# A change to a kernel

A Trainium2 kernel in raw Bass. Each change is traced through the code before it is run; then its result is given, and at the end why.

## The inputs

From the reference program:

~~~python
D_MODEL = 1024
BATCH = 1
SEQ = 512
DEPTH = 2
DEC_BATCH = 8
DEC_SEQ = 4
PAST_LEN = 512
PAGE_SIZE = 128
N_EVEN = (DEPTH + 1) // 2
N_ODD = DEPTH // 2
SSM_HEADS = 16
SSM_HEAD_DIM = 64
D_SSM = SSM_HEADS * SSM_HEAD_DIM
SSM_GROUPS = 2
D_STATE = 128
SSD_CONV = 4
SSD_CHUNK = 128
CONV_DIM = D_SSM + 2 * SSM_GROUPS * D_STATE
ATT_HEADS = 16
ATT_HEAD_DIM = 64
D_ATT = ATT_HEADS * ATT_HEAD_DIM
Q_BLOCK = 128
SB_SCALE = ATT_HEAD_DIM ** -0.5
SB_BIAS_INIT = -6.0
_S0 = D_SSM
_S1 = _S0 + CONV_DIM
_S2 = _S1 + SSM_HEADS
_S3 = _S2 + D_ATT
_S4 = _S3 + D_ATT
SPLIT_EVEN = (_S0, _S1, _S2, _S3, _S4)
IN_EVEN = _S4 + D_ATT
D_SC = D_MODEL
SC_WIDTH = 3
N_EXPERT_GROUPS = 4
EXPERTS_PER_GROUP = 8
N_EXPERTS = N_EXPERT_GROUPS * EXPERTS_PER_GROUP
TOP_K = 2
D_EXPERT = 256
RMS_EPS = 1e-6
kernel_name = "hybrid_ssd_stickbreak_shortconv_hmoe_step"
~~~

The reference program's inputs, by name, type and shape:

~~~text
x_prompt: float32 [1, 512, 1024]
x_sample: float32 [8, 4, 1024]
c_prompt: float32 [1, 1024]
c_sample: float32 [8, 1024]
state_ssm: float32 [1, 8, 16, 64, 128]
state_ssd_conv: float32 [1, 8, 3, 1536]
cache_k: float32 [1, 40, 128, 16, 64]
cache_v: float32 [1, 40, 128, 16, 64]
page_table: int32 [8, 4]
state_short_conv: float32 [1, 8, 2, 1024]
ada_w: float32 [2, 1024, 6144]
ada_b: float32 [2, 6144]
ln_mix_g: float32 [2, 1024]
ln_ffn_g: float32 [2, 1024]
mix_w_in: float32 [1, 1024, 5648]
mix_w_out: float32 [1, 2048, 1024]
ssd_conv_w: float32 [1, 4, 1536]
ssd_conv_b: float32 [1, 1536]
ssd_dt_bias: float32 [1, 16]
ssd_a_log: float32 [1, 16]
ssd_d: float32 [1, 16]
ssd_norm_g: float32 [1, 1024]
sb_bias: float32 [1, 16]
sc_w_in: float32 [1, 1024, 3072]
sc_conv_w: float32 [1, 3, 1024]
sc_w_out: float32 [1, 1024, 1024]
moe_w_group: float32 [2, 1024, 4]
moe_b_group: float32 [2, 4]
moe_w_router: float32 [2, 1024, 32]
moe_b_router: float32 [2, 32]
moe_w_gate: float32 [2, 32, 1024, 256]
moe_w_up: float32 [2, 32, 1024, 256]
moe_w_down: float32 [2, 32, 256, 1024]
final_g: float32 [1024]
~~~

## The kernel

This version passes the check below. Parts that the changes do not touch are left out, as marked.

~~~python
from contextlib import ExitStack
import concourse.bass as bass
from concourse import mybir
F32 = mybir.dt.float32
F32R = mybir.dt.float32r
I32 = mybir.dt.int32
ALU = mybir.AluOpType
ACT = mybir.ActivationFunctionType
AX_X = mybir.AxisListType.X
P = 128
D = 1024
KT = D // P
TP = 512
NB, NQ = 8, 4
TS = NB * NQ
# ... lines 16 to 22 left out
XT = 12
# ... lines 24 to 26 left out
CAP = 64
OVB = -(-((2 * T - 1) // CAP) // 4) * 4
# ... lines 29 to 41 left out
class Chain:
    def __init__(self, eng, sem):
        self.eng, self.sem, self.n = eng, sem, 0
# ... lines 45 to 54 left out
class Trunk:
    def __init__(self, nc, ctx, io):
        self.nc, self.ctx, self.io = nc, ctx, io
        self.phase_sems = []
        self.offset = {}
        sb = self.sb
        self.xT = sb("xT", [P, KT, T])
        self.hT = sb("hT", [P, KT, T])
        self.mod = sb("mod", [P, 96, NC9])
        self.small = sb("small", [P, N_SMALL])
        self.ident = sb("ident", [P, P])
        self.ones = sb("ones", [P, P])
        self.neg_ones = sb("neg_ones", [P, P])
        self.neg_tri = sb("neg_tri", [P, P])
        self.tri_le = sb("tri_le", [P, P])
        self.tri_lt = sb("tri_lt", [P, P])
        self.same = sb("same", [TS, TS])
        self.tri_same = sb("tri_same", [TS, TS])
        self.member = sb("member", [TS, NB])
        self.hT_r = self.split_view("hT", [P, KT, T])
        self.acc = self.sb("acc", [P, T])
        self.w_ready = [self.sem(f"w_ready{b}") for b in range(2)]
        self.w_hi = [self.sem(f"w_hi{b}") for b in range(2)]
        self.w_lo = [self.sem(f"w_lo{b}") for b in range(2)]
        self.mm_done = [[self.sem(f"mm_done{b}{t}") for t in range(2)] for b in range(2)]
        self.ps_free = [[self.sem(f"ps_free{b}{t}") for t in range(2)] for b in range(2)]
        self.phase_sems = []
        self.rounds = 0
    def sb(self, name, shape, dt=F32, ctx=None):
        self.offset[name] = -(-self.nc.sbuf_base // 32) * 32
        return (ctx or self.ctx).enter_context(self.nc.sbuf_tensor(name, shape, dt))
# ... lines 86 to 89 left out
    def sem(self, name):
        one = self.nc.alloc_semaphore(name=name)
        self.phase_sems.append(one)
        return one
# ... lines 94 to 104 left out
    nc, io = k.nc, k.io
# ... lines 106 to 156 left out
class Part:
    def __init__(self, w, steps, products, take, scalar_takes_all=False, beside=None):
        self.source = w
        self.w, self.rounds, self.products, self.take = w.rearrange("(k p) n -> p k n", p=P), steps // 2, products, take
        self.scalar_takes_all, self.beside = scalar_takes_all, beside
def feature_products(nc, x_hi, x_lo, kt):
    def products(hi, lo, t, ps):
        for h in range(2):
            cols = slice(h * HALF, (h + 1) * HALF)
            for j in range(kt):
                f = slice(t * P, (t + 1) * P)
                for n, (w, x) in enumerate(((hi, x_hi), (hi, x_lo), (lo, x_hi))):
                    last = nc.tensor.matmul(ps[:, h, 0:HALF], w[:, j, f], x(j)[:, cols],
                                            start=(j == 0 and n == 0), stop=(j == kt - 1 and n == 2))
        return last
    return products
class Slots:
    def __init__(self, k, name, kt, w, ctx, held_at=None):
        self.k = k
        self.aim(w)
        names = [f"{name}_w{b}" for b in range(2)]
        if held_at is None:
            self.raw = [k.sb(n, [P, kt, 256], ctx=ctx) for n in names]
        else:
            k.offset[names[0]] = held_at
            self.raw = [k.nc.alloc_sbuf_tensor_at(names[0], [P, kt, 256], F32, offset=held_at),
                        k.sb(names[1], [P, kt, 256], ctx=ctx)]
        self.lo = [k.split_view(n, [P, kt, 256]) for n in names]
        self.hi = [k.sb(f"{name}_hi{b}", [P, kt, 256], F32R, ctx=ctx) for b in range(2)]
    begin = None
    def aim(self, w):
        self.first, self.ahead = w.rearrange("(k p) n -> p k n", p=P), False
    def load(self, sp):
        for b in range(2):
            sp.dma_start(self.raw[b][:, :, :], self.first[:, :, b * 256:(b + 1) * 256]).then_inc(self.k.w_ready[b], 16)
    def split_first(self, pool):
        k = self.k
        self.ahead = True
        pool.wait_ge(k.w_ready[0], 16 * (k.rounds + 1))
        k.nc.gpsimd.tensor_copy(self.hi[0][:, :, :], self.raw[0][:, :, :]).then_inc(k.w_hi[0], 1)
        pool.wait_ge(k.w_hi[0], k.rounds + 1)
        k.nc.gpsimd.tensor_tensor(self.lo[0][:, :, :], self.raw[0][:, :, :], self.hi[0][:, :, :], ALU.subtract)\
         .then_inc(k.w_lo[0], 1)
        pool.wait_ge(k.w_lo[0], k.rounds + 1)
class HeldSlot:
    def __init__(self, k, w_z, w_x, at):
        self.k = k
        self.w_z, self.first = (w.rearrange("(k p) n -> p k n", p=P) for w in (w_z, w_x))
        view = lambda name, dt, offset: k.nc.alloc_sbuf_tensor_at(name, [P, KT, 256], dt, offset=offset)
        self.raw, self.lo, self.hi = [view("held_w", F32, at)], [view("held_w_r", F32R, at)], [
            view("held_hi", F32R, at + 8192)]
        self.ready, self.upper, self.lower, self.used, self.kept = (
            k.sem("zp_" + n) for n in ("ready", "upper", "lower", "used", "kept"))
    def load(self, sp, n):
        if n:
            sp.wait_ge(self.used, 4 * n)
        if n < 4:
            sp.dma_start(self.raw[0][:, :, :], self.w_z[:, :, n * 256:(n + 1) * 256]).then_inc(self.ready, 16)
        else:
            sp.dma_start(self.raw[0][:, :, :], self.first[:, :, 0:256]).then_inc(self.k.w_ready[0], 16)
    def high(self, act, n):
        k = self.k
        if n < 4:
            act.wait_ge(self.ready, 16 * (n + 1))
            k.nc.scalar.activation(self.hi[0][:, :, :], self.raw[0][:, :, :], ACT.Copy).then_inc(self.upper, 1)
        else:
            act.wait_ge(k.w_ready[0], 16 * (k.rounds + 1))
            k.nc.scalar.activation(self.hi[0][:, :, :], self.raw[0][:, :, :], ACT.Copy).then_inc(k.w_hi[0], 1)
    def low(self, dve, n):
# ... lines 226 to 232 left out
    def products(self, pe, n, ps, h_hi, h_lo):
        nc = self.k.nc
        pe.wait_ge(self.lower, n + 1)
        for t in range(2):
            f = slice(t * P, (t + 1) * P)
            for h in range(2):
                cols = slice(h * HALF, (h + 1) * HALF)
                u = 4 * n + 2 * t + h
                if u >= 2:
                    pe.wait_ge(self.kept, u - 1)
# ... lines 243 to 247 left out
    def keep(self, act, n, ps, zs):
        for t in range(2):
            for h in range(2):
                act.wait_ge(self.used, 4 * n + 2 * t + h + 1)
                self.k.nc.scalar.activation(zs[:, 2 * n + t, h * HALF:(h + 1) * HALF], ps[h][:, 0:HALF], ACT.Copy)\
                    .then_inc(self.kept, 1)
# ... lines 254 to 258 left out
        self.ahead = True
class Begun:
    def __init__(self, k, name):
        self.k, self.stack = k, ExitStack()
        self.ps = [[k.ps(f"{name}_ps{b}{t}", [P, 2, 512], self.stack) for t in range(2)] for b in range(2)]
    def products(self, pe, slots, x_hi, x_lo, low, count):
# ... lines 265 to 268 left out
        for j in range(KT):
            pe.wait_ge(low, count(j))
# ... lines 271 to 280 left out
def phase_project(k, name, kt, parts, slots=None, next_w=None, begun=None):
    nc = k.nc
    base = k.rounds
    with ExitStack() as ctx:
        slots = slots or Slots(k, name, kt, parts[0].source, ctx)
        raw, lo, hi = slots.raw, slots.lo, slots.hi
# ... lines 287 to 311 left out
        with nc.Block() as block:
            @block.sync
            def _(sp):
# ... lines 315 to 318 left out
                for n, part in enumerate(parts):
                    a = 1 if n == 0 else 0
                    if part.rounds - a > 0:
                        with sp.Fori(0, part.rounds - a) as i:
                            for b in range(2):
                                sp.wait_ge(k.mm_done[b][1], i + (firsts[n] + a))
                                sp.dma_start(raw[b][:, :, :], part.w[:, :, bass.ds(i * 512 + (a * 512 + b * 256), 256)])\
                                  .then_inc(k.w_ready[b], 16)
                if next_w is not None:
                    slots.aim(next_w)
                    slots.ahead = True
                    for b in range(2):
                        sp.wait_ge(k.mm_done[b][1], k.rounds)
                        sp.dma_start(raw[b][:, :, :], slots.first[:, :, b * 256:(b + 1) * 256]).then_inc(k.w_ready[b], 16)
# ... lines 333 to 342 left out
            def _(dve):
                def low(b, r):
# ... lines 345 to 364 left out
            def _(act):
                def high(b, r):
                    act.wait_ge(k.w_ready[b], r * 16)
                    nc.scalar.activation(hi[b][:, :, :], raw[b][:, :, :], ACT.Copy).then_inc(k.w_hi[b], 1)
# ... lines 369 to 386 left out
def copies_to(nc, dst, first=0, pad=0):
    def at(tile):
# ... lines 389 to 391 left out
class AdaWeights:
    COLS = 2048
    def __init__(self, k, name, parts, slots, ctx, at=None):
        self.k, self.parts, self.slots = k, parts, slots
        if at is None:
            self.w = k.sb(f"{name}_w", [P, slots, self.COLS], ctx=ctx)
            self.rows = k.sb(f"{name}_rows", [P, 512], ctx=ctx)
        else:
            self.w = k.nc.alloc_sbuf_tensor_at(f"{name}_w", [P, slots, self.COLS], F32, offset=at)
            self.rows = k.nc.alloc_sbuf_tensor_at(f"{name}_rows", [P, 512], F32, offset=at + slots * self.COLS * 4)
        self.ready = [k.sem(f"{name}_ready{j}") for j in range(slots)]
        self.used, self.copied, self.turned, self.out, self.folded = (
            k.sem(f"{name}_{n}") for n in ("used", "copied", "turned", "out", "folded"))
    def load(self, sp, part, j):
        layer, third = self.parts[part]
        slot = (part * KT + j) % self.slots
        sp.dma_start(self.w[:, slot, :], self.k.io["ada_w"][layer][j * P:(j + 1) * P,
                                                                  third * self.COLS:(third + 1) * self.COLS])\
          .then_inc(self.ready[slot], 16)
# ... lines 411 to 441 left out
def phase_start(k, ada, h_hi, slots, begun):
# ... lines 443 to 446 left out
    with ExitStack() as ctx:
# ... lines 448 to 452 left out
        with nc.Block() as block:
# ... lines 454 to 480 left out
            def _(act):
# ... lines 482 to 489 left out
                nc.scalar.activation(ada.rows[:, :], ps, ACT.Copy).then_inc(ada.copied, 1)
                act.wait_ge(k.w_ready[0], 16 * (k.rounds + 1))
                nc.scalar.activation(slots.hi[0][:, :, :], slots.raw[0][:, :, :], ACT.Copy).then_inc(k.w_hi[0], 1)
                for j in range(KT):
                    act.wait_ge(s["scaled"], j + 1)
                    nc.scalar.activation(h_hi[:, j, 0:TP], k.hT[:, j, 0:TP], ACT.Identity,
                                         bias=k.mod[:, shift0 + j, 0:1]).then_inc(s["high"], 1)
                    if j == 1:
                        act.wait_ge(s["samples"], 1)
                        nc.scalar.activation(h_hi[:, 0:KT, TP:T], k.hT[:, :, TP:T], ACT.Copy).then_inc(s["high"], 1)
                act.wait_ge(k.w_ready[1], 16 * (k.rounds + 1))
                nc.scalar.activation(slots.hi[1][:, :, :], slots.raw[1][:, :, :], ACT.Copy).then_inc(k.w_hi[1], 1)
            @block.vector
            def _(dve):
# ... lines 504 to 524 left out
                def low(j):
                    dve.wait_ge(s["high"], j + 1 if j < 2 else j + 2)
                    V.scalar_tensor_tensor(out=k.hT_r[:, j, 0:TP], in0=k.hT[:, j, 0:TP], scalar=k.mod[:, shift0 + j, 0:1],
                                           in1=h_hi[:, j, 0:TP], op0=ALU.add, op1=ALU.subtract).then_inc(s["low"], 1)
# ... lines 529 to 540 left out
                dve.wait_ge(s["high"], 3)
                V.tensor_tensor(k.hT_r[:, :, TP:T], k.hT[:, :, TP:T], h_hi[:, 0:KT, TP:T], ALU.subtract).then_inc(s["low"], 1)
# ... lines 543 to 550 left out
                dve.wait_ge(s["low"], KT + 1)
    slots.ahead = True
def phase_qkv(k, vtok, h_hi, slots, begun):
    nc = k.nc
    def scaled(first, scale):
        at = lambda tile: by_half(k.qk[:, bass.ds(tile + first, 1), :].rearrange("p a t -> p (a t)"))
# ... lines 557 to 576 left out
def phase_attention_prompt(k, vtok, mixT, qn, kn, ada):
# ... lines 578 to 590 left out
    kept, stored = k.sem("qk_kept"), k.sem("kv_stored")
    def at(step):
        return step // 4, 3 - step % 4
    with ExitStack() as ctx:
# ... lines 595 to 615 left out
        with nc.Block() as block:
            @block.sync
            def _(sp):
                stores = [(k.io["kT"], k.kT)] + [(k.io["v"][a:a + m, :], vtok[0:m, i, :])
                                                 for i, (a, m) in enumerate(TOK)]
                for m in range(len(ada.parts) * KT):
                    if m >= ada.slots:
                        sp.wait_ge(ada.used, m - ada.slots + 1)
                        if stores:
                            sp.dma_start(*stores.pop()).then_inc(stored, 16)
                    ada.load(sp, m // KT, m % KT)
                sp.wait_ge(stored, 16 * (1 + TT))
# ... lines 628 to 682 left out
            def _(dve):
# ... lines 684 to 696 left out
                def low(step):
# ... lines 698 to 724 left out
            def _(act):
# ... lines 726 to 747 left out
                nc.scalar.activation(neg_tri_r[:, :], k.neg_tri[:, :], ACT.Copy).then_inc(s["signs"], 1)
                nc.scalar.activation(neg_ones_r[:, :], k.neg_ones[:, :], ACT.Copy).then_inc(s["signs"], 1)
# ... lines 750 to 756 left out
                for dst, src in ((qn, k.qT), (kn, k.kT)):
                    nc.scalar.activation(dst[:, :, :, :], src[:, :, TP:T].rearrange("p k (b q) -> p k b q", q=NQ),
                                         ACT.Copy).then_inc(kept, 1)
                act.wait_ge(kept, 2)
# ... lines 761 to 776 left out
def phase_attention_sample(k, mixT, qn, kn, zs, h_hi, held):
# ... lines 778 to 791 left out
    with ExitStack() as ctx:
# ... lines 793 to 816 left out
        with nc.Block() as block:
# ... lines 818 to 1000 left out
            def _(act):
# ... lines 1002 to 1022 left out
                for t in range(ROUNDS):
# ... lines 1024 to 1030 left out
                    nc.scalar.activation(wT[:, t % 2, :, :], tr_ps[:, :, :], ACT.Copy).then_inc(s["wt"], 1)
# ... lines 1032 to 1037 left out
def phase_ssd_project(k, xc, zs, dt_tok, h_hi, held):
    nc, io = k.nc, k.io
    loaded, kept_done, stored, own_d, mult, conv, sample = (
        k.sem("cv_" + n) for n in ("loaded", "kept", "stored", "own_d", "mult", "conv", "sample"))
# ... lines 1042 to 1045 left out
    with ExitStack() as ctx:
        held.second(ctx)
        raw = k.sb("cv_raw", [P, XT, 3 + T], ctx=ctx)
        raw_s = k.sb("cv_raws", [P, XT, NB, 3 + NQ], ctx=ctx)
        tmp = k.sb("cv_tmp", [P, XT, NB, NQ], ctx=ctx)
        kept = k.sb("cv_kept", [P, XT, 3 + TS], ctx=ctx)
# ... lines 1052 to 1060 left out
        def begin(sp):
            sp.dma_start(held.raw[1][:, :, :], held.first[:, :, 256:512]).then_inc(k.w_ready[1], 16)
# ... lines 1063 to 1097 left out
        def silu(act, step):
            act.wait_ge(conv, 6 * (step + 1))
            for i in (2 * step, 2 * step + 1):
                nc.scalar.activation(xc[:, i, 0:TP], xc[:, i, 0:TP], ACT.Silu, bias=k.col("conv_b", i)).then_inc(act_done, 1)
        def conv_scalar(act, step):
            if step:
                first_tap(act, step - 1)
            if step < 4:
                for i in (2 * step, 2 * step + 1):
                    nc.scalar.activation(zs[:, i, :], zs[:, i, :], ACT.Silu).then_inc(act_done, 1)
# ... lines 1108 to 1116 left out
        with nc.Block() as block:
            @block.sync
            def _(sp):
                sp.dma_start(k.xT[:, :, :], io["xT"].rearrange("(k p) t -> p k t", p=P)).then_inc(stored, 16)
                sp.wait_ge(kept_done, 2)
                sp.dma_start(io["conv_out"], kept[:, :, :]).then_inc(stored, 16)
                sp.wait_ge(stored, 32)
# ... lines 1124 to 1138 left out
            def _(dve):
# ... lines 1140 to 1148 left out
                V.tensor_copy(kept[:, :, 0:3], raw[:, :, TP:TP + 3]).then_inc(kept_done, 1)
                V.tensor_copy(kept[:, :, 3:3 + TS], raw[:, :, 3 + TP:3 + T]).then_inc(kept_done, 1)
# ... lines 1151 to 1156 left out
                own.step(V.tensor_scalar(dt_tok[:, :, :], u[:, :, :], 0.0, None, ALU.max))
# ... lines 1158 to 1178 left out
                own.step(V.tensor_tensor(dt_tok[:, :, :], dt_tok[:, :, :], w1[:, :, :], ALU.add))
            @block.scalar
            def _(act):
                first_tap(act, STEPS - 1)
                for step in (STEPS - 2, STEPS - 1):
                    silu(act, step)
                act.wait_ge(sample, 1)
                nc.scalar.activation(xc[:, :, TP:T], xc[:, :, TP:T], ACT.Silu).then_inc(act_done, 1)
                nc.scalar.preload_act_table_set("natural_log_exp_and_others")
                act.wait_ge(u_done, 1)
                nc.scalar.activation(u[:, :, :], u[:, :, :], ACT.Exp).then_inc(l_done, 1)
# ... lines 1190 to 1196 stand in the diff
    N = len(UNITS)
    POS = {u: i for i, u in enumerate(UNITS)}
    SAMPLE = POS[4, 0]
    ROUNDS = NB // 2
    GROUPS = ((0, 4), (4, 8), (8, 10))
    PREPARE = {0: [(1, 0)], 1: [(1, 1)], 2: [(1, 2)], 3: [(1, 3)],
               4: [(2, 0)], 5: [(2, 1), (4, 0)], 6: [(2, 2), (4, 1)], 7: [(2, 3), (4, 2), (4, 3)],
# ... lines 1204 to 1208 left out
    for step in range(N):
# ... lines 1210 to 1219 left out
    names = ("made", "tr", "trc", "dA", "ac_mm", "aexp", "own_d", "xdt", "xw", "cb", "cbc", "mat", "mat4", "sums",
             "e", "decx", "m", "cs", "y", "yo", "sload", "stored", "bm", "skip4", "decayed", "oc", "masked", "own_p",
# ... lines 1222 to 1225 left out
    with ExitStack() as ctx:
        x_tok = nc.alloc_sbuf_tensor_at("x_tok", [P, 2, D], F32, offset=k.offset["hold"])
        b_tok = k.sb("b_tok", [P, 2, 2 * NS], ctx=ctx)
        xdt = nc.alloc_sbuf_tensor_at("xdt", [P, 2, D], F32, offset=k.offset["hold"] + 8192)
        x4 = nc.alloc_sbuf_tensor_at("x4", [TS, D], F32, offset=k.offset["hT"])
        xd4 = nc.alloc_sbuf_tensor_at("xd4", [TS, D], F32, offset=k.offset["hT"] + 4096)
        bm = nc.alloc_sbuf_tensor_at("bm", [TS, NB, 2 * NS], F32, offset=k.offset["hT"] + 8192)
        zeros = nc.alloc_sbuf_tensor_at("ss_zeros", [P, 256], F32, offset=k.offset["hT"] + 16384)
        b4 = nc.alloc_sbuf_tensor_at("b4", [TS, 2 * NS], F32, offset=k.offset["qn"])
# ... lines 1235 to 1248 left out
        e4 = nc.alloc_sbuf_tensor_at("e4", [P, NB, H, NQ], F32, offset=k.offset["acc"])
        om = k.sb("ss_om", [P, 8, HD], ctx=ctx)
        oc = k.sb("ss_oc", [P, ROUNDS, 2, HD], ctx=ctx)
        skip4 = nc.alloc_sbuf_tensor_at("skip4", [P, KT, TS], F32, offset=k.offset["kn"])
        st = k.sb("st", [P, 2, D], ctx=ctx)
        sst = k.sb("sst", [P, NB, D], ctx=ctx)
# ... lines 1255 to 1272 left out
        with nc.Block() as block:
            @block.sync
            def _(sp):
                sp.dma_start(sst[:, :, :], io["ssm_state"]).then_inc(s["sload"], 16)
                sp.wait_ge(s["zeroed"], 1)
                for i in range(NE * CAP, NBLK * CAP, P):
                    sp.dma_start(k.y_rows[i:i + P, :].rearrange("p (c f) -> p c f", c=4),
                                 zeros[:, :].unsqueeze(1).to_broadcast([P, 4, 256])).then_inc(s["stored"], 16)
                for g in range(2):
                    sp.wait_ge(emptied[g], bank_no["chunk", 3] + 1)
                sp.dma_start(io["ssm_p"], st[:, 1, :]).then_inc(s["stored"], 16)
# ... lines 1284 to 1291 stand in the diff
                pe.wait_ge(s["dA"], 2)
                for c in range(4):
                    nc.tensor.matmul(ac_ps[:, c * H:(c + 1) * H], tri_gt[:, :], dA[:, c, :], start=True, stop=True)
                nc.tensor.matmul(ac_ps[0:TS, 64:80], gt_same[:, :], dA[0:TS, 4, :], start=True, stop=True)
                nc.tensor.matmul(ac_ps[:, 80:144], k.ones[:, :], dA[:, 0:4, :], start=True, stop=True)
                nc.tensor.matmul(ac_ps[:, 160:288], k.ones[0:TS, :], dAm[:, :, :], start=True, stop=True)\
                  .then_inc(s["ac_mm"], 1)
                def turn(c, part):
# ... lines 1300 to 1303 left out
                    for i in range(g0, g1):
                        last = nc.tensor.transpose(tr_ps[0:n, (i - g0) * P:(i - g0 + 1) * P], xc[:, i, a:a + n],
                                                   k.ident[:, :])
                    last.then_inc(s["tr"], 1)
                    if part == 2:
# ... lines 1309 to 1312 left out
                        for g in range(2):
                            last = nc.tensor.matmul(ac_ps[0:n, 256 + g * P:256 + g * P + n], xc[:, 8 + g, a:a + n],
                                                    xc[:, 10 + g, a:a + n], start=True, stop=True)
# ... lines 1316 to 1332 left out
                def outputs(i):
# ... lines 1334 to 1346 left out
                    pe.wait_ge(s["cs"], i + 1)
# ... lines 1348 to 1368 left out
                def sample_sums(t):
                    if t == 0:
                        pe.wait_ge(s["cs"], SAMPLE + 1)
# ... lines 1372 to 1413 left out
            def _(dve):
# ... lines 1415 to 1522 left out
                def update(b):
                    dve.wait_ge(s["decayed"], b + 1)
                    for g in range(2):
                        f = slice(g * 512, (g + 1) * 512)
                        dve.wait_ge(filled[g], bank_no["update", b] + 1)
                        V.tensor_tensor(sst[:, b, f], sst[:, b, f], st_ps[g][:, :], ALU.add).then_inc(emptied[g], 1)
# ... lines 1529 to 1551 left out
                dve.wait_ge(s["yo"], N)
            @block.scalar
            def _(act):
                nc.scalar.activation(neg_a[:, :], k.small[:, COLS["a_log"][0]:COLS["a_log"][1]], ACT.Exp)\
                  .then_inc(s["aexp"], 1)
                def keep(c, part):
# ... lines 1558 to 1565 left out
                    nc.scalar.activation(dst, tr_ps[0:n, 0:(g1 - g0) * P], ACT.Copy).then_inc(s["trc"], 1)
# ... lines 1567 to 1574 left out
                def exponentials(i):
# ... lines 1576 to 1578 left out
                    if i == SAMPLE + 3:
                        act.wait_ge(s["cs"], SAMPLE + 1)
# ... lines 1581 to 1604 left out
                act.wait_ge(s["decx"], N)
                act.wait_ge(s["cs"], N)
                act.wait_ge(s["cb"], len(cb_no))
                for j in range(4):
                    nc.scalar.activation(hi_late[:, 8 + j, :], mixT[:, KT + j, :], ACT.Copy).then_inc(s["upper"], 1)
                act.wait_ge(s["upper"], 4)
            @block.gpsimd
            def _(pool):
# ... lines 1613 to 1619 left out
                def with_c(i):
# ... lines 1621 to 1623 left out
                    if c == 4:
                        by_row = e_t[:, i % 3, :].rearrange("p (h b q) -> p h b q", h=H, b=NB)
                        for g in range(2):
                            hh = slice(8 * g, 8 * g + 8)
                            w = xc[:, 10 + g, a:a + n].rearrange("p (b q) -> p b q", q=NQ).unsqueeze(1)
                            ins = nc.gpsimd.tensor_tensor(e4[:, :, hh, :].rearrange("p b h q -> p h b q"), by_row[:, hh, :, :],
                                                          w.to_broadcast([P, 8, NB, NQ]), ALU.mult)
                            if g:
                                ins.then_inc(s["cs"], 1)
# ... lines 1633 to 1637 left out
                    w = xc[:, 10 + q // 2, a:a + n].unsqueeze(1).to_broadcast([P, 4, n])
                    nc.gpsimd.tensor_tensor(e, e, w, ALU.mult).then_inc(s["cs"], 1)
                for i in range(N):
# ... lines 1641 to 1645 left out
                    if i == 5:
                        d_skip = k.col("d_skip", 0, KT).unsqueeze(2).to_broadcast([P, KT, TS])
                        nc.gpsimd.tensor_tensor(skip4[:, :, :], xc[:, 0:KT, TP:T], d_skip, ALU.mult)\
                          .then_inc(s["skip4"], 1)
                    if i == 7:
                        pool.wait_ge(s["trc"], turn_no[4, 2] + 1)
                        nc.gpsimd.tensor_tensor(bm[:, :, :], b4[:, :].unsqueeze(1).to_broadcast([TS, NB, 2 * NS]),
                                                k.member[:, :].unsqueeze(2).to_broadcast([TS, NB, 2 * NS]), ALU.mult)\
                          .then_inc(s["bm"], 1)
                    for b in DECAY_AT.get(i, ()):
                        pool.wait_ge(filled[(b // 2) % 2], bank_no["sums", b // 2] + 1)
                        nc.gpsimd.tensor_tensor(by_head(sst[:, b, :]), by_head(sst[:, b, :]),
# ... lines 1658 to 1680 stand in the diff
        for i, (a, m) in enumerate(TOK):
            for g in range(2):
                last = nc.tensor.matmul(self.stat[0:m, 2 * i + g:2 * i + g + 1], self.xc[:, 4 * g, a:a + m],
                                        k.ones[:, 0:1], start=True, stop=True, skip_group_check=True)
        last.then_inc(self.mean, 1)
    def spread_out(self, pe):
        k, nc = self.k, self.k.nc
# ... lines 1688 to 1692 left out
                                        k.ident[0:m, 0:m], start=True, stop=True, skip_group_check=True)
        last.then_inc(self.spread, 1)
    def first_block(self, pe, ps, x_hi, x_lo, base):
        k, nc = self.k, self.k.nc
        hi, lo = self.slots.hi[0], self.slots.lo[0]
        upper, lower = range(KT, 2 * KT), range(KT)
        def add(t, tiles, w, x, start=False, stop=False):
# ... lines 1700 to 1710 stand in the diff
        self.statistics(pe)
        pe.wait_ge(k.ps_free[0][1], base + 1)
        add(1, upper, hi, x_hi, start=True)
        self.spread_out(pe)
        pe.wait_ge(self.lo_half, 1)
        for t in range(2):
            add(t, upper, lo, x_hi)
        pe.wait_ge(self.turn_low, KT)
# ... lines 1719 to 1721 left out
        pe.wait_ge(self.high, KT)
# ... lines 1723 to 1727 left out
        pe.wait_ge(self.low, KT)
        for t in range(2):
            add(t, lower, hi, x_lo, stop=True).then_inc(k.mm_done[0][t], 1)
    def vector_part(self, dve, x_hi):
        k, V = self.k, self.k.nc.vector
        mixT, xc, hi, lo, raw = self.mixT, self.xc, self.slots.hi, self.slots.lo, self.slots.raw
        def add(j):
            if j % 4:
# ... lines 1736 to 1738 left out
                V.tensor_tensor(xc[:, j // 4 * 4, :], xc[:, j // 4 * 4, :], xc[:, j, :], ALU.add).then_inc(self.added, 1)
        def attention_low(j):
            if j >= 4:
                dve.wait_ge(self.turn_high, j - 3)
            V.tensor_tensor(self.mix_r[:, KT + j, :], mixT[:, KT + j, :], x_hi(KT + j), ALU.subtract)\
             .then_inc(self.turn_low, 1)
        for j in range(KT):
            V.tensor_tensor(mixT[:, j, :], mixT[:, j, :], self.zs[:, j, :], ALU.mult).then_inc(self.gated, 1)
# ... lines 1747 to 1749 left out
        half = slice(KT, 2 * KT)
        dve.wait_ge(self.hi_half, 1)
        V.tensor_tensor(lo[0][:, half, :], raw[0][:, half, :], hi[0][:, half, :], ALU.subtract).then_inc(self.lo_half, 1)
# ... lines 1753 to 1767 left out
        for j in range(KT):
            V.scalar_tensor_tensor(out=mixT[:, j, :], in0=mixT[:, j, :], scalar=k.col("norm_g", j),
                                   in1=self.bc[j // 4][:, 0:T], op0=ALU.mult, op1=ALU.mult).then_inc(self.scaled, 1)
        half = slice(0, KT)
        dve.wait_ge(k.w_hi[0], k.out_base + 1)
        V.tensor_tensor(lo[0][:, half, :], raw[0][:, half, :], hi[0][:, half, :], ALU.subtract).then_inc(k.w_lo[0], 1)
        for j in range(KT):
            dve.wait_ge(self.high, j + 1)
            V.tensor_tensor(self.mix_r[:, j, :], mixT[:, j, :], x_hi(j), ALU.subtract).then_inc(self.low, 1)
    def scalar_part(self, act, x_hi):
        k, nc = self.k, self.k.nc
        hi, raw = self.slots.hi, self.slots.raw
        for j in range(KT):
            act.wait_ge(self.gated, j + 1)
# ... lines 1782 to 1790 stand in the diff
        n = 2 * TT - 2
        act.wait_ge(self.eps, 2)
        nc.scalar.activation(self.rs[:, 0:n], self.rs[:, 0:n], ACT.Sqrt).then_inc(self.root, 1)
        nc.scalar.activation(self.rs[0:TS, n:n + 2], self.rs[0:TS, n:n + 2], ACT.Sqrt).then_inc(self.root, 1)
        for j in range(KT):
            act.wait_ge(self.scaled, j + 1)
            nc.scalar.activation(x_hi(j), self.mixT[:, j, :], ACT.Copy).then_inc(self.high, 1)
def phase_out_project(k, name, kt, x_hi, x_lo, layer, chunk, slots, lead=None):
# ... lines 1799 to 1804 left out
    raw, lo, hi = slots.raw, slots.lo, slots.hi
    own_d, summed, squared, added = (k.sem(f"{name}_{n}") for n in ("own", "summed", "squared", "added"))
    with ExitStack() as ctx:
# ... lines 1808 to 1810 left out
        products = feature_products(nc, x_hi, x_lo, kt)
        if lead:
            lead.place(ctx, ps[1])
        with nc.Block() as block:
            @block.sync
            def _(sp):
                if lead:
                    lead.load(sp)
                elif not slots.ahead:
                    slots.load(sp)
                for n in range(2, BLOCKS):
                    b = n % 2
                    sp.wait_ge(k.mm_done[b][1], base + n // 2)
                    sp.dma_start(raw[b][:, :, :], slots.first[:, :, n * 256:(n + 1) * 256]).then_inc(k.w_ready[b], 16)
                if lead:
                    lead.stores(sp)
            @block.tensor
            def _(pe):
                if lead:
                    lead.first_block(pe, ps[0], x_hi, x_lo, base)
                for n in range(1 if lead else 0, BLOCKS):
# ... lines 1832 to 1837 left out
            def _(dve):
                own = Chain(dve, own_d)
                V = nc.vector
                def low(n):
# ... lines 1842 to 1881 left out
            def _(act):
                nc.scalar.preload_act_table_set("sqrt_and_others")
                def high(n):
                    b = n % 2
                    act.wait_ge(k.w_ready[b], 16 * (base + n // 2 + 1))
                    nc.scalar.activation(hi[b][:, :, :], raw[b][:, :, :], ACT.Copy).then_inc(k.w_hi[b], 1)
# ... lines 1888 to 1902 left out
class Norm:
    def __init__(self, k, name, layer, chunk, ctx, stat_ps, bc_ps):
        self.k, self.layer, self.chunk = k, layer, chunk
        self.rs = k.sb(f"{name}_rs", [P, TT], ctx=ctx)
        self.stat_ps, self.bc_ps = stat_ps, bc_ps
        self.mean, self.eps, self.root, self.rstd, self.spread, self.scaled, self.shifted, self.own_s = (
            k.sem(f"{name}_{n}") for n in ("mean", "eps", "root", "rstd", "spread", "scaled", "shifted", "own"))
        self.sample = k.sem(f"{name}_sample")
# ... lines 1911 to 1953 left out
def phase_short_conv(k, gT, h_hi, buf, slots, next_w, begun):
    nc, io = k.nc, k.io
    own_d, kept_done, mult, conv, cu = (k.sem("sc_" + n) for n in ("own", "kept", "mult", "conv", "cu"))
    with ExitStack() as ctx:
# ... lines 1958 to 1960 left out
        kept = k.sb("sc_kept", [P, KT, 2 + TS], ctx=ctx)
# ... lines 1962 to 1968 left out
        half = ConvHalf(k, gT, proj, upper_lower, kept, kept_done, slots)
        def conv_vector(dve, step):
            if step == 0:
# ... lines 1972 to 1985 left out
                nc.vector.tensor_copy(kept[:, :, 0:2], cur[:, :, TP:TP + 2]).then_inc(kept_done, 1)
                nc.vector.tensor_copy(kept[:, :, 2:2 + TS], new).then_inc(kept_done, 1)
# ... lines 1988 to 2010 left out
        def conv_scalar(act, step):
            if step == 0:
                act.wait_ge(cu, KT + 1)
            for j in range(PER * step, PER * (step + 1)):
                nc.scalar.activation(gT[:, j, 0:TP], cur[:, j, 0:TP], ACT.Copy, scale=k.col("sc_w", j)).then_inc(mult, 1)
# ... lines 2016 to 2024 left out
        half.last = PER * (STEPS - 1)
        phase_out_project(k, "out1", KT, half.hi, half.lo, 1, 2, slots, half)
class ConvHalf:
    def __init__(self, k, gT, proj, upper_lower, kept, kept_done, slots):
        self.k, self.gT, self.proj, self.parts, self.kept, self.kept_done = k, gT, proj, upper_lower, kept, kept_done
        self.slots = slots
        self.gated, self.high, self.low, self.stored = (k.sem("sc_" + n) for n in ("gated", "high", "low", "stored"))
# ... lines 2032 to 2039 left out
    def lower(self, dve, a, z):
        for j in range(a, z):
            dve.wait_ge(self.high, j + 1)
            self.k.nc.vector.tensor_tensor(self.lo(j), self.gT[:, j, :], self.hi(j), ALU.subtract).then_inc(self.low, 1)
    def upper(self, act, a, z):
        for j in range(a, z):
            act.wait_ge(self.gated, j + 1)
            self.k.nc.scalar.activation(self.hi(j), self.gT[:, j, :], ACT.Copy).then_inc(self.high, 1)
    def place(self, ctx, ps):
        return
    def load(self, sp):
        sp.wait_ge(self.kept_done, 2)
        sp.dma_start(self.k.io["sc_out"], self.kept[:, :, :]).then_inc(self.stored, 16)
    def stores(self, sp):
        sp.wait_ge(self.stored, 16)
    def first_block(self, pe, ps, x_hi, x_lo, base):
        k, nc = self.k, self.k.nc
        hi, lo = self.slots.hi[0], self.slots.lo[0]
        pe.wait_ge(k.w_lo[0], base + 1)
        for tiles in (range(0, self.last), range(self.last, KT)):
            pe.wait_ge(self.low, tiles[-1] + 1)
# ... lines 2061 to 2078 left out
class Routing:
    def __init__(self, k, ctx, layer):
        self.layer = layer
        self.tok = k.sb(f"route{layer}_tok", [CAP, NBLK], I32, ctx=ctx)
        self.slot = k.sb(f"route{layer}_slot", [P, 2, TT], I32, ctx=ctx)
        self.weight = k.sb(f"route{layer}_weight", [P, 2, TT], ctx=ctx)
        self.more = k.sb(f"route{layer}_more", [1, 1 + OVB], I32, ctx=ctx)
        self.w = k.sb(f"route{layer}_w", [P, KT, 36], ctx=ctx)
        self.w_ready = k.sem(f"route{layer}_w_ready")
    def load(self, k, sp):
        sp.dma_start(self.w[:, :, :], k.io["w_route"][self.layer].rearrange("(k p) n -> p k n", p=P))\
          .then_inc(self.w_ready, 16)
def phase_route(k, layer, r, ahead):
    nc, io = k.nc, k.io
# ... lines 2093 to 2096 left out
    stored = [k.sem(f"{nm}stored{i}") for i in range(TT)]
    with ExitStack() as ctx:
        sb = lambda n, shape, dt=F32: k.sb(nm + n, shape, dt, ctx=ctx)
# ... lines 2100 to 2136 left out
        with nc.Block() as block:
# ... lines 2138 to 2155 left out
            def _(pe):
                norm.statistics(pe)
                pe.wait_ge(r.w_ready, 16)
# ... lines 2159 to 2205 left out
            def _(act):
                norm.root_of(act)
                nc.scalar.activation(tri_r[:, :], k.tri_lt[:, :], ACT.Copy).then_inc(s["mats"], 1)
                nc.scalar.activation(ones_r[:, :], k.ones[:, :], ACT.Copy).then_inc(s["mats"], 1)
# ... lines 2210 to 2212 left out
                def keep_rows(i):
                    m = TOK[i][1]
                    a = TOK[i][0]
                    for n in range(2):
                        act.wait_ge(s["tr"], 2 * i + n + 1)
                        if i == 4 and n == 0:
                            act.wait_ge(stored[0], 16)
# ... lines 2220 to 2222 left out
                    act.dma_start(k.h_rows[a:a + m, :], rows[0:m, i % 4, :]).then_inc(stored[i], 16)
                act.wait_ge(s["lt"], 1)
                nc.scalar.activation(lgT[0:36, :], lt_ps[0:36, 0:256 + TS], ACT.Copy).then_inc(s["ltc"], 1)
                nc.scalar.activation(lgT[64:100, 0:256], lt_ps[64:100, 0:256], ACT.Copy).then_inc(s["ltc"], 1)
# ... lines 2227 to 2349 left out
class Experts:
    SLOTS = 6
    def __init__(self, k, layer, ctx):
        self.k, self.layer = k, layer
        self.gu = [k.sb(f"ex{layer}_gu{b}", [P, 2, KT, DE], ctx=ctx) for b in range(self.SLOTS - 1)]
        self.gu.append(k.nc.alloc_sbuf_tensor_at(f"ex{layer}_gu_h", [P, 2, KT, DE], F32, offset=k.offset["hT"]))
        self.dn = [k.sb(f"ex{layer}_dn{b}", [P, 2, D], ctx=ctx) for b in range(self.SLOTS)]
        self.gu_ready = [k.sem(f"ex{layer}_gu_ready{b}") for b in range(self.SLOTS)]
        self.dn_ready = [k.sem(f"ex{layer}_dn_ready{b}") for b in range(self.SLOTS)]
# ... lines 2359 to 2376 left out
def phase_experts(k, layer, r, ex):
    nc, io = k.nc, k.io
    nm = f"ex{layer}_"
    S, MORE = ex.SLOTS, 4
    with ExitStack() as ctx:
        sb = lambda n, shape, dt=F32: k.sb(nm + n, shape, dt, ctx=ctx)
# ... lines 2383 to 2476 left out
        def scalar_main(act):
            def keep_result(n):
# ... lines 2479 to 2482 left out
                nc.scalar.activation(yo[p][:, :], y_ps[p][:, :], ACT.Copy).then_inc(done["yo"], 1)
# ... lines 2484 to 2497 left out
        def block_programs(pass_name, rounds, first, load_slot, w_ready):
# ... lines 2499 to 2518 left out
            def tensor_program(pe):
                with pe.Fori(0, rounds) as i:
                    for b in range(MORE):
# ... lines 2522 to 2527 left out
                        pe.wait_ge(w_ready[b], i * 48 + 48)
# ... lines 2529 to 2554 left out
            def scalar_program(act):
# ... lines 2556 to 2558 left out
                with act.Fori(0, rounds) as i:
                    for b in range(MORE):
# ... lines 2561 to 2565 left out
                        nc.scalar.activation(yo[p][:, :], y_ps[p][:, :], ACT.Copy).then_inc(sems["yo"], 1)
# ... lines 2567 to 2617 left out
def phase_combine(k, layer, r, h_hi=None, slots=None, buf=None, begun=None):
# ... lines 2619 to 2627 left out
    with ExitStack() as ctx:
# ... lines 2629 to 2642 left out
        with nc.Block() as block:
            @block.sync
            def _(sp):
                if slots:
                    slots.load(sp)
                    sp.dma_start(buf[:, :, :, :], k.io["sc_state"]).then_inc(s["stored"], 16)
                    sp.wait_ge(s["stored"], 16)
                if final:
                    out = k.io["yT"].rearrange("(k p) t -> p k t", p=P)
                    for j in range(KT):
                        sp.wait_ge(s["scaled"], j + 1)
                        sp.dma_start(out[:, j, :], k.hT[:, j, :]).then_inc(s["stored"], 16)
                    sp.wait_ge(s["stored"], 16 * KT)
            @block.gpsimd
            def _(pool):
                for t, (a, m) in enumerate(TOK):
                    for i in range(2):
                        nc.gpsimd.indirect_dma_start(out=y[0:m, t, i, :], out_offset=None, in_=k.y_rows,
                                                     in_offset=bass.IndirectOffsetOnAxis(ap=r.slot[0:m, i, t:t + 1],
                                                                                         axis=0),
                                                     bounds_check=NBLK * CAP - 1, oob_is_err=False).then_inc(gathered[t], 16)
# ... lines 2664 to 2702 left out
            def _(act):
                nc.scalar.preload_act_table_set("sqrt_and_others")
                if slots:
                    for b in range(2):
                        act.wait_ge(k.w_ready[b], 16 * (k.rounds + 1))
                        nc.scalar.activation(slots.hi[b][:, :, :], slots.raw[b][:, :, :], ACT.Copy).then_inc(k.w_hi[b], 1)
# ... lines 2709 to 2725 left out
                if not final:
                    for j in range(KT):
                        act.wait_ge(s["scaled"], j + 1)
                        nc.scalar.activation(h_hi[:, j, 0:TP], k.hT[:, j, 0:TP], ACT.Identity,
                                             bias=k.mod[:, shift0 + j, 0:1]).then_inc(s["high"], 1)
                        if j == 1:
                            act.wait_ge(s["samples"], 1)
                            nc.scalar.activation(h_hi[:, :, TP:T], k.hT[:, :, TP:T], ACT.Copy).then_inc(s["high"], 1)
            @block.vector
            def _(dve):
# ... lines 2736 to 2788 left out
                def low(j):
                    dve.wait_ge(s["high"], j + 1 if j < 2 else j + 2)
                    V.scalar_tensor_tensor(out=k.hT_r[:, j, 0:TP], in0=k.hT[:, j, 0:TP], scalar=k.mod[:, shift0 + j, 0:1],
                                           in1=h_hi[:, j, 0:TP], op0=ALU.add, op1=ALU.subtract).then_inc(s["low"], 1)
# ... lines 2793 to 2802 left out
                dve.wait_ge(s["high"], 3)
                V.tensor_tensor(k.hT_r[:, :, TP:T], k.hT[:, :, TP:T], h_hi[:, :, TP:T], ALU.subtract).then_inc(s["low"], 1)
                for j in range(KT):
# ... lines 2806 to 2808 left out
                    low(j)
                dve.wait_ge(s["low"], KT + 1)
        if slots:
            slots.ahead = True
def moe(k, layer, ctx):
    r = Routing(k, ctx, layer)
    with ExitStack() as c:
        ex = Experts(k, layer, c)
        def ahead(sp, rows_read, count):
            r.load(k, sp)
            ex.load_ahead(sp, rows_read, count)
        phase_route(k, layer, r, ahead)
# ... lines 2821 to 2823 left out
def build(nc, io):
    with ExitStack() as ctx:
        k = Trunk(nc, ctx, io)
        k.h_rows = nc.dram_tensor("h_rows", (T, D), F32).ap()
        k.y_rows = nc.dram_tensor("y_rows", (NBLK * CAP, D), F32).ap()
        k.cT = k.sb("cT_sb", [P, KT, 32])
        with ExitStack() as c0:
            mixT = k.sb("mixT", [P, 2 * KT, T], ctx=c0)
            mix_r = k.split_view("mixT", [P, 2 * KT, T])
            h_hi = mix_r
            qn = k.sb("qn", [P, KT, NB, NQ], ctx=c0)
            kn = k.sb("kn", [P, KT, NB, NQ], ctx=c0)
            with ExitStack() as c:
# ... lines 2837 to 2839 left out
                with ExitStack() as cw:
                    ada = AdaWeights(k, "ada", [(0, 0)], 6, cw, k.offset["qk"])
                    phase_constants(k, ada)
                    slots = Slots(k, "qkv", KT, io["mix_w_in"][:, 2576:3600], cw)
# ... lines 2844 to 2846 left out
                with ExitStack() as cw:
                    rest = [(0, 1), (0, 2), (1, 0), (1, 1), (1, 2)]
                    phase_attention_prompt(k, vtok, mixT, qn, kn, AdaWeights(k, "ada_rest", rest, 3, cw))
            with ExitStack() as cs:
                zs = k.sb("zs", [P, KT, T], ctx=cs)
                k.sb("hold", [P, 2 * KT, 256], ctx=cs)
                held = HeldSlot(k, io["mix_w_in"][:, 0:1024], io["mix_w_in"][:, 1024:2560], k.offset["hold"])
                phase_attention_sample(k, mixT, qn, kn, zs, h_hi, held)
                k.recycle()
                xc = k.sb("xc", [P, XT, T], ctx=cs)
# ... lines 2857 to 2866 stand in the diff
            r = moe(k, 0, c)
            gT = k.sb("gT", [P, KT, T], ctx=c)
            slots = Slots(k, "sc", KT, io["sc_w_in"][:, D:3 * D], c)
            with ExitStack() as c1:
                h_hi = k.sb("h_hi", [P, KT, T], F32R, ctx=c1)
                buf = k.sb("sc_buf", [P, KT, NB, 2], ctx=c1)
                begun = Begun(k, "sc")
# ... lines 2874 to 2878 left out
def kernel(x_prompt, x_sample, c_prompt, c_sample, state_ssm, state_ssd_conv, cache_k, cache_v, page_table,
           state_short_conv, ada_w, ada_b, ln_mix_g, ln_ffn_g, mix_w_in, mix_w_out, ssd_conv_w, ssd_conv_b,
# ... lines 2881 to 2894 left out
    before = (np.arange(NQ)[None] < p % NQ).astype(np.float32)
# ... lines 2896 to 2923 left out
    io = {n: nc.dram_tensor("in_" + n, a.shape, mybir.dt.from_np(a.dtype), kind="ExternalInput").ap()
          for n, a in inputs.items()}
    io.update({n: nc.dram_tensor("out_" + n, shape, F32, kind="ExternalOutput").ap() for n, shape in outputs.items()})
# ... lines 2927 to 2941 left out
~~~

## The check

Each version is built for the chip and then run in the instruction-level simulator with its race detector on. The run must end, and the outputs must be finite and agree with the reference within bounds. A version can fail by a data race, a semaphore race, a deadlock, NaN or inf, wrong values, a read of memory that it has not written, or a refusal by the build. The simulator fills memory that was never written with NaN and refuses most reads of bytes that still belong to an earlier tile.

## Change 1, to the kernel above

~~~diff
--- before.py
+++ after.py
@@ -1190,7 +1190,16 @@
                 act.wait_ge(u_done, 2)
                 nc.scalar.activation(dt_ln[:, :, :], w1[:, :, :], ACT.Ln).then_inc(l_done, 1)
                 act.wait_ge(act_done, XT + KT + 1)
-def phase_ssd(k, xc, hi_late, mixT, dt_tok):
+class OutAhead:
+    KEPT = 3
+    def __init__(self, k, w, at):
+        self.k, self.w = k, w.rearrange("(k p) n -> p k n", p=P)
+        self.raw = k.nc.alloc_sbuf_tensor_at("out_ahead", [P, 2 * KT, 256], F32, offset=at)
+        self.w_half, self.late = k.sem("oa_w_half"), k.sem("oa_late")
+    def load(self, sp):
+        sp.dma_start(self.raw[:, KT:2 * KT, :], self.w[:, KT:2 * KT, 0:256]).then_inc(self.w_half, 16)
+        sp.dma_start(self.raw[:, 0:KT, :], self.w[:, 0:KT, 0:256]).then_inc(self.k.w_ready[0], 16)
+def phase_ssd(k, xc, hi_late, mixT, dt_tok, out_ahead):
     nc, io = k.nc, k.io
     UNITS = [(0, q) for q in range(4)] + [(1, q) for q in range(4)] + [(4, 0)]
     UNITS += [(2, q) for q in range(4)] + [(3, q) for q in range(4)]
@@ -1284,8 +1293,12 @@
                 for b in range(NB):
                     for g in range(2):
                         sp.wait_ge(emptied[g], bank_no["update", b] + 1)
-                    sp.dma_start(io["ssm_s"][:, b, :], sst[:, b, :]).then_inc(s["stored"], 16)
-                sp.wait_ge(s["stored"], 16 * (1 + NB + OVB * CAP // P))
+                    kept = b >= NB - out_ahead.KEPT
+                    sp.dma_start(io["ssm_s"][:, b, :], sst[:, b, :]).then_inc(out_ahead.late if kept else s["stored"], 16)
+                    if b == NB - 3:
+                        sp.wait_ge(s["y"], N)
+                        out_ahead.load(sp)
+                sp.wait_ge(s["stored"], 16 * (1 + NB - out_ahead.KEPT + OVB * CAP // P))
             @block.tensor
             def _(pe):
                 pe.wait_ge(s["made"], 4)
@@ -1658,23 +1671,22 @@
                                                 cds[:, b, :].unsqueeze(2).to_broadcast([P, H, HD]), ALU.mult)\
                           .then_inc(s["decayed"], 1)
 class GatedHalf:
-    def __init__(self, k, zs, mixT, mix_r, hi_gated, xc, slots):
+    def __init__(self, k, zs, mixT, mix_r, hi_gated, xc, slots, ahead):
+        self.ahead, self.w_half = ahead, ahead.w_half
         self.k, self.zs, self.mixT, self.mix_r, self.hi, self.xc, self.slots = k, zs, mixT, mix_r, hi_gated, xc, slots
         (self.gated, self.squared, self.added, self.mean, self.eps, self.root, self.rstd, self.spread, self.scaled,
-         self.high, self.low, self.turn_low, self.turn_high, self.w_half, self.hi_half, self.lo_half) = (
+         self.high, self.low, self.turn_low, self.turn_high, self.hi_half, self.lo_half) = (
             k.sem("gn_" + n) for n in ("gated", "squared", "added", "mean", "eps", "root", "rstd", "spread", "scaled",
-                                       "high", "low", "turn_low", "turn_high", "w_half", "hi_half", "lo_half"))
+                                       "high", "low", "turn_low", "turn_high", "hi_half", "lo_half"))
     def place(self, ctx, ps):
         self.rs = self.k.sb("gn_rs", [P, 2 * TT], ctx=ctx)
         self.bc = [t.rearrange("p a b -> p (a b)") for t in ps]
         self.stat = self.bc[0][:, T:T + 2 * TT]
     def load(self, sp):
         raw, w = self.slots.raw, self.slots.first
-        sp.dma_start(raw[0][:, KT:2 * KT, :], w[:, KT:2 * KT, 0:256]).then_inc(self.w_half, 16)
-        sp.dma_start(raw[0][:, 0:KT, :], w[:, 0:KT, 0:256]).then_inc(self.k.w_ready[0], 16)
         sp.dma_start(raw[1][:, :, :], w[:, :, 256:512]).then_inc(self.k.w_ready[1], 16)
     def stores(self, sp):
-        return
+        sp.wait_ge(self.ahead.late, 16 * self.ahead.KEPT)
     def statistics(self, pe):
         k, nc = self.k, self.k.nc
         pe.wait_ge(self.added, 6)
@@ -1700,11 +1712,12 @@
             f = slice(t * P, (t + 1) * P)
             for h in range(2):
                 for j in tiles:
+                    if t == h == 0 and start and j >= KT + 4:
+                        pe.wait_ge(self.turn_high, j - KT - 3)
                     last = nc.tensor.matmul(ps[t][:, h, 0:HALF], w[:, j, f], x(j)[:, h * HALF:(h + 1) * HALF],
                                             start=start and j == tiles[0], stop=stop and j == tiles[-1],
                                             skip_group_check=True)
             return last
-        pe.wait_ge(self.turn_high, 4)
         pe.wait_ge(self.hi_half, 1)
         pe.wait_ge(k.ps_free[0][0], base + 1)
         add(0, upper, hi, x_hi, start=True)
@@ -1782,9 +1795,10 @@
             nc.scalar.activation(self.xc[:, j, :], self.mixT[:, j, :], ACT.Square).then_inc(self.squared, 1)
             if j < 4:
                 nc.scalar.activation(x_hi(KT + 4 + j), self.mixT[:, KT + 4 + j, :], ACT.Copy).then_inc(self.turn_high, 1)
-        act.wait_ge(self.w_half, 16)
-        half = slice(KT, 2 * KT)
-        nc.scalar.activation(hi[0][:, half, :], raw[0][:, half, :], ACT.Copy).then_inc(self.hi_half, 1)
+            if j == 1:
+                act.wait_ge(self.w_half, 16)
+                half = slice(KT, 2 * KT)
+                nc.scalar.activation(hi[0][:, half, :], raw[0][:, half, :], ACT.Copy).then_inc(self.hi_half, 1)
         act.wait_ge(k.w_ready[0], 16 * (k.out_base + 1))
         half = slice(0, KT)
         nc.scalar.activation(hi[0][:, half, :], raw[0][:, half, :], ACT.Copy).then_inc(k.w_hi[0], 1)
@@ -2857,10 +2871,11 @@
                 hi_gated = k.split_view("xc", [P, XT, T])
                 dt_tok = k.sb("dt_tok", [P, TT, H], ctx=cs)
                 phase_ssd_project(k, xc, zs, dt_tok, h_hi, held)
-                phase_ssd(k, xc, hi_gated, mixT, dt_tok)
+                out_ahead = OutAhead(k, io["mix_w_out"], k.offset["hold"])
+                phase_ssd(k, xc, hi_gated, mixT, dt_tok, out_ahead)
                 mix_hi = lambda j: hi_gated[:, j, :] if j < KT + 4 else k.hT_r[:, j - KT, :]
                 slots = Slots(k, "out0", 2 * KT, io["mix_w_out"], cs, k.offset["hold"])
-                lead = GatedHalf(k, zs, mixT, mix_r, hi_gated, xc, slots)
+                lead = GatedHalf(k, zs, mixT, mix_r, hi_gated, xc, slots, out_ahead)
                 phase_out_project(k, "out0", 2 * KT, mix_hi, lambda j: mix_r[:, j, :], 0, 2, slots, lead)
         k.recycle()
         with ExitStack() as c:
~~~

### Trace

1. The hunks, in order.
 - `OutAhead` is new. It holds the view `out_ahead` [P,16,256] F32 at `hold` and the semaphores `oa_w_half` and `oa_late`. It issues two loads of the first out-projection block.
 - `phase_ssd` SP: the `ssm_s` stores of b = 5, 6, 7 increment `late`. The loads are issued after the b = 5 store and `s["y"]`, and the final `stored` count shrinks.
 - `GatedHalf`: `w_half` comes from `OutAhead`, the `raw[0]` loads are removed, and `stores` waits for `late`.
 - `first_block`: the single wait `turn_high` 4 becomes waits per tile.
 - `scalar_part`: the `w_half` wait and the upper-half copy move to j == 1.
 - `build`: creates `OutAhead` and passes it on.

2. Bytes of the early load. One row of the view is 16·256·4 = 16384 B, exactly `hold` (`[P, 2 * KT, 256]`). Tiles 0..7 cover hold+0..8191, which is `x_tok` ([P,2,D] = 8192 B). Tiles 8..15 cover hold+8192..16383, which is `xdt`. Is either still read when SP issues the loads?

3. SP has passed `emptied[g] >= bank_no["chunk",3]+1` for both g, so the chunk 3 state sums are finished and evacuated, and whatever turned x_tok/xdt into their operands came earlier. It then passes the waits for updates 0..5 and `s["y"] >= N`. UNITS has 4+4+1+4+4 = 17 entries, the last being (3,3). `decx`, `cs` and `yo` are all waited to N elsewhere, so N fits a count per unit. The body of `outputs` is left out, so the engine that increments `y` is not printed. As a product count it covers the last read of `xdt`, since matmuls complete in program order. The sample unit uses `x4` and `xd4` at hT, and the skip uses `xc`. No printed reader of `hold` is left over.

4. Can SP stall for ever there? Updates 6 and 7 are done by PE, DVE and Pool. Nothing printed in them waits for an SP store, and the `stored` increments are awaited only by SP. The y products need no SP work after `sload` and the zero rows. No cycle shows.

5. Counts of `stored`: one for ssm_p, OVB·CAP/P zero-row stores, and b = 0..4, five stores. The wait is 16·(1 + 8 − 3 + OVB·CAP/P), the same number. `late` receives 3·16 = 48, and `stores` waits 16·3 = 48. Both are full totals, so another DMA's increments cannot fill in for a missing one.

6. `w_ready[0]` now gets its increment one phase early. `scalar_part` waits `16 * (k.out_base + 1)`. The early load replaces one increment of 16 with one of 16. Nobody in the printed part of `phase_ssd` waits on it. The next increment, for n = 2, follows `mm_done[0][1] >= base + 1`, after the first block was consumed. `w_ready[1]` still comes from `load`. `k.recycle()` stands before `xc` is made and again after the out projection, never between the creation and the use of the two new semaphores. The balance is one more semaphore: `w_half` moved and `late` was added.

7. Readers in the next phase. `slots.raw[0]` is `out0_w0` at `held_at = k.offset["hold"]`, the same 16384 B, with the same dtype and shape as `out_ahead`. ACT reads the upper half after `w_half` 16 and the lower half after `w_ready[0]`. DVE reads the upper half of raw after `hi_half`, which follows ACT's wait, and the lower half after `w_hi[0]`. Each read lies behind a full 16 of its own DMA.

8. Late stores: `sst` belongs to the `phase_ssd` context, so its bytes are free when `Slots(... "out0" ...)` allocates. Do new tiles fall on sst[:, 5:8] while those DMAs still read? Take base B after `dt_tok`. Out0 puts `w1`, `hi0` and `hi1` there, 3·16384 = 49152 B, plus `gn_rs` (40 B) and the unseen tiles of lines 1808 to 1810. In `phase_ssd`, `b_tok` takes 2048, then come the unseen tiles of lines 1235 to 1248 (U bytes), `om` 2048, `oc` 2048, `st` 8192, then `sst`. Row b = 5 starts at B + 14336 + U + 20480 = B + 34816 + U. The slots stay clear if U >= 14336.

9. What is known of U: `e_t` is indexed `i % 3` with 512 columns, 6144 B if fp32. The masked matrices, `cb`, `dA`, `dAm`, `cds` and others also need space. At most some of these sit in reused regions. Two more 6 to 8 KiB tiles reach 14336. An upper bound: the persistent tiles, `mixT`, `zs`, `hold` and `xc` come to about 143000 B, leaving about 70000 B under 208 KiB, of which the printed ssd tiles take 47104. U may thus reach about 22900. Three kept rows, rather than more, agrees with a border at that place. The deciding lines are left out, so no overlap is shown; this remains the weakest point.

10. The bytes rewritten soonest, by the `raw[1]` DMA, are B..B+16383. Row 5 starts at or above B + 34816 even with U = 0, so that immediate write is safe. `hi0` reaches B+32767, also below. Only `hi1` (B+32768..49151) and the small tiles could touch it.

11. `late` is awaited by SP inside the out projection's block, before later phases allocate. The DVE updates of rows 6 and 7 precede their stores through `emptied`. Each store is ordered after its data.

12. PE waits: `add(0, upper, hi, x_hi, start=True)` at h = 0 runs j = 8..15. Tiles 8..11 are the `hi_late` copies of the earlier phase (`upper` 4 was waited). j = 12 waits `turn_high` 1, 13 waits 2, and 15 waits 4. ACT writes `x_hi(KT+4+j)`, tiles 12, 13, 14, 15, in that order. h = 1 and t = 1 follow with 4 already met. The group start is at `tiles[0]` and is unchanged.

13. ACT at j == 1: two squares and two turn copies are issued, then it waits for `w_half`, a DMA issued a phase earlier with nothing behind it, so it arrives. DVE's `gated` loop does not depend on ACT in the printed lines. DVE's `attention_low(4..7)` needs `turn_high` 1..4, and ACT provides 3 and 4 after `hi_half` without waiting for DVE's lows. DVE's wait for `hi_half` is now met earlier. PE holds no wait that ACT needs at that point, so no circle forms. The copy SBUF to SBUF into F32R is the same instruction as before.

14. Weighing: semaphore counts, aliasing and PE order all close. The riskiest access is the early DMA over `xdt`, closed by `sp.wait_ge(s["y"], N)` with the `emptied` chunk 3 waits. The second is the store from freed `sst` rows, which depends on unseen sizes and would be a data race if they were small. The forecast is a pass.

Verdict before the run: it passes the check (chance of passing: 77 in 100).

### Result

The version read memory that it had not written, or went out of bounds.

~~~text
RuntimeError: Attempt to read data for sbuf tensor out0_w0_7663 (id: 113) accessed memory that's potentially conflicting with
  - out_ahead_6588 (line 1197, 
~~~

## Trying a fix

The message says that a read through `out0_w0` met bytes that conflict with `out_ahead`, the tensor allocated at line 1197; the rest of the message is cut. Change 1 moved the first loads of `raw[0]` out of `GatedHalf.load` into `OutAhead.load`, which writes through its own tensor at `hold`. `Slots` then allocates `out0_w0` over the same 16·256·4 = 16384 bytes, and nothing writes through that name before `scalar_part` reads `raw[0][:, half, :]` for `hi_half`. Equal addresses do not suffice: the bytes still belong to `out_ahead`. The repair must make the writer and all readers of `raw[0]` use one tensor. Replacing the list entry also covers the lower half, DVE's two subtractions and the later reloads, which all take `slots.raw`. `raw[1]` is loaded and read under its own name.

~~~diff
--- before.py
+++ after.py
@@ -2876,4 +2876,5 @@
                 mix_hi = lambda j: hi_gated[:, j, :] if j < KT + 4 else k.hT_r[:, j - KT, :]
                 slots = Slots(k, "out0", 2 * KT, io["mix_w_out"], cs, k.offset["hold"])
+                slots.raw[0] = out_ahead.raw
                 lead = GatedHalf(k, zs, mixT, mix_r, hi_gated, xc, slots, out_ahead)
                 phase_out_project(k, "out0", 2 * KT, mix_hi, lambda j: mix_r[:, j, :], 0, 2, slots, lead)
~~~

Every load and every read of the first raw slot now names `out_ahead`, with the old shape, dtype and offset, so the refused read is gone. The `lo` view is found by offset and stays as it was; counts and space totals do not change. The run stopped early in the out projection, so the stores of `sst` rows 5 to 7 against `out0_hi1` remain untested. Their distance rests on left-out tiles, and that is the main risk. Chance of passing: 80 in 100.

The patched version passed the check.

The pass confirms that `out_ahead` as writer and reader satisfies the check, and no race was reported for the late `sst` stores; the patched version was not run on a chip. The patch only quiets the check: addresses, waits and data are as before, and no overlap is given up. `out0_w0` stays allocated but unused; `Slots.__init__` could take the tensor instead. That `split_view` goes by offset rests on left-out lines, and so does the engine that increments `y`, on which the order of the early load behind the last read of `xdt` rests.

## Why change 1 failed

The deciding rule comes from the check: bytes written under one tensor still belong to it when another tensor reads them, whatever the semaphores say. Before the change, `GatedHalf.load` wrote through `raw[0]`, the tensor then read. The code settles that a chip would not be harmed by this pair: offset, shape and dtype are equal, and each read follows a full 16 of its own DMA. This is read from the code; no chip run was made.

The trace in hindsight. Step 7 went wrong. It noted that `raw[0]` is `out0_w0` at `held_at`, "the same 16384 B, with the same dtype and shape as `out_ahead`", and took equal bytes as enough. It then tested only the semaphores and never asked who writes the bytes under the name `out0_w0` before the first read. The deleted lines of `GatedHalf.load` gave the answer.

Step 14 repeated the miss: it said that aliasing closes, called the DMA over `xdt` the riskiest access and forecast a pass. The counts of 17 units, 48 for `late` and 16·(1 + 8 − 3 + OVB·CAP/P) hold.

To carry over. When a write moves to a new tensor, for example a load moved to an earlier phase through `alloc_sbuf_tensor_at`, check under which tensor each later reader takes the bytes. Most reads through a second tensor at the same offset fail this check while the bytes were last written under the first, even when the addresses and the waits are right; a refused read needs the first tensor, or bytes written through the second.
